# Adaptive-norm transformer layer with mLSTM heads, windowed attention and convolutional feed-forward

A Trainium2 kernel in Tile, and a series of changes to it. Each change is traced through the code, then its result is given.

The kernel normalizes 1024 tokens of 1024 channels, transposes them on TensorE, applies a modulated gain and shift, and keeps the result as `hi`/`lo` pairs in `hT` so that `mm3` can multiply with three products. Weight units pass through the tags `raw`, `hi` and `lo` with three slots each: a DMA fills `raw`, ScalarE copies `hi`, and a subtraction gives `lo`. `token_group` runs the token-major projections block by block and hands each PSUM bank to an evacuation function for gates, values, attention or output gates. `ml_head` then computes the four gated linear-attention heads, and the output projection and a feed-forward of seven block products follow. Semaphores come from tracked reads and writes of tiles; `order` adds placement edges only, `behind` adds synchronized ones, and `front` and `second` fix the code order on engines.

## The inputs

The reference program's inputs, by name, type and shape:

~~~text
x: float32 [1, 1024, 1024]
c: float32 [1, 1024]
w_ada: float32 [1, 1024, 6144]
b_ada: float32 [1, 6144]
pre_mix_g: float32 [1, 1024]
w_in: float32 [1, 1024, 2824]
ml_conv_w: float32 [1, 4, 1024]
ml_conv_b: float32 [1, 1024]
ml_i_b: float32 [1, 4]
ml_f_b: float32 [1, 4]
ml_norm_g: float32 [1, 4, 128]
attn_sinks: float32 [1, 8]
attn_norm_g: float32 [1, 512]
w_out: float32 [1, 1024, 1024]
post_mix_g: float32 [1, 1024]
pre_ffn_g: float32 [1, 1024]
w_up: float32 [1, 1024, 5632]
ffn_conv_w: float32 [1, 3, 5632]
ffn_conv_b: float32 [1, 5632]
w_down: float32 [1, 2816, 1024]
post_ffn_g: float32 [1, 1024]
~~~

## The kernel

This version passes the check below. Parts that the changes do not touch are left out, as marked.

~~~python
import math
from contextlib import ExitStack
import numpy as np
import concourse.bass as bass
import concourse.tile as tile
from concourse import mybir
from concourse._compat import with_exitstack
F32 = mybir.dt.float32
F32R = mybir.dt.float32r
AF = mybir.ActivationFunctionType
ALU = mybir.AluOpType
AX = mybir.AxisListType
PSUM = bass.MemoryType.PSUM
DRAM = bass.MemoryType.DRAM
P = 128
D = 1024
S = 1024
NB = S // P
KD = D // P
ML_H = 4
HD = 128
ATT_H = 8
DFF = 2816
NFF = DFF // P
EPS = 1e-6
NEG = -1e30
C_BADA = 0
C_PREMIX = C_BADA + 48
C_PREFFN = C_PREMIX + 8
C_POSTMIX = C_PREFFN + 8
C_POSTFFN = C_POSTMIX + 8
C_MIXG = C_POSTFFN + 8
C_MLCW = C_MIXG + 8
C_MLCB = C_MLCW + 32
C_FCW = C_MLCB + 8
C_FCB = C_FCW + 3 * 2 * NFF
NCOL = C_FCB + 2 * NFF
K_ID = 0
K_COS = K_ID + 128
K_SIN = K_COS + 256
NCONST = K_SIN + 256
VG = 264
VW = HD + 2
ATT0 = ML_H * VW
MIXC = ATT0 + 512
@with_exitstack
def layer_kernel(
# ... lines 48 to 51 left out
    c: bass.AP,
    ccol: bass.AP,
    w_vg: bass.AP,
    w_in: bass.AP,
# ... lines 56 to 61 left out
    out: bass.AP,
    dbg=None,
):
    nc = tc.nc
    V, A, G, T = nc.vector, nc.scalar, nc.gpsimd, nc.tensor
    def f(ap):
        return ap.bitcast(F32)
    def bc(ap, axis, shape):
        return ap.unsqueeze(axis).to_broadcast(shape)
    def split(hi, lo, src, eng=V):
        return A.copy(hi, src), eng.tensor_tensor(lo, src, f(hi), op=ALU.subtract)
    def mm3(ps, lh, ll, rh, rl, first, last):
        T.matmul(ps, lh, rh, start=first, stop=False)
        T.matmul(ps, lh, rl, start=False, stop=False)
        return T.matmul(ps, ll, rh, start=False, stop=last)
    def rstd_of(dst, ssq, n):
        G.tensor_scalar(dst, ssq, 1.0 / n, EPS, op0=ALU.mult, op1=ALU.add)
        G.tensor_tensor(dst, dst, neghalf[:, : dst.shape[1]], op=ALU.pow)
    cp = ctx.enter_context(tc.tile_pool(name="const", bufs=1))
    drp = ctx.enter_context(tc.tile_pool(name="scratch", bufs=1, space=DRAM))
    ident = cp.tile([P, P], F32, name="ident")
    cv = cp.tile([P, NCOL], F32, name="cv")
    rw = cp.tile([P, 16], F32, name="rw")
    ones = cp.tile([P, P], F32, name="ones")
    neghalf = cp.tile([P, 8], F32, name="neghalf")
    mod = cp.tile([P, 48], F32, name="mod")
    gains = cp.tile([P, 4, 8], F32, name="gains")
    nsink = cp.tile([P, 8], F32, name="nsink")
    g_mix, g_ffn, p_mix, p_ffn = (gains[:, i, :] for i in range(4))
    g_dram = drp.tile([2, D], F32, name="g_dram")
    u_dram = drp.tile([2, 32, P], F32, name="u_dram")
    x1_dram = drp.tile([S, D], F32, name="x1_dram")
    hp = ctx.enter_context(tc.tile_pool(name="hT", bufs=1))
    mixp = ctx.enter_context(tc.tile_pool(name="mix", bufs=1))
    wp = ctx.enter_context(tc.tile_pool(name="w", bufs=1))
    px = ctx.enter_context(tc.tile_pool(name="psum_x", bufs=1, space=PSUM))
    adap = tc.alloc_tile_pool(name="ada", bufs=1, side="right")
    py = tc.alloc_tile_pool(name="psum_y", bufs=1, space=PSUM)
    mm = lambda name: px.tile([P, 512], F32, tag="mm", bufs=2, name=name)
    pB = lambda name: px.tile([P, 512], F32, tag="B", bufs=2, name=name)
    pA = lambda name: py.tile([P, 512], F32, tag="A", bufs=2, name=name)
    pC = lambda name: py.tile([P, 512], F32, tag="C", bufs=2, name=name)
    def block_tile(b, name):
        return mixp.tile([P, MIXC], F32, tag=f"mix{b}", name=name)
    def transposed_pair(i, name):
        return tuple(hp.tile([P, KD, 512], F32R, tag=f"{part}{i}", name=f"{name}{part}{i}") for part in ("hi", "lo"))
    def w_raw(name):
        return wp.tile([P, 4 * VG], F32, tag="raw", bufs=3, name=name)
    def w_pair(name):
        return tuple(wp.tile([P, 4 * VG], F32R, tag=part, bufs=3, name=f"{name}{part}") for part in ("hi", "lo"))
    rests = {}
    def w_unit(src, w, name, engs=(V,), dst=None):
        raw = w_raw(f"{name}raw")
        nc.sync.dma_start(raw[:, :w], src)
        hi, lo = (dst or w_pair)(name)
        n = w // len(engs)
        for i, eng in enumerate(engs):
            s = slice(i * n, (i + 1) * n)
            rests[name] = split(hi[:, s], lo[:, s], raw[:, s], eng)[1]
        return hi, lo
    cb = adap.tile([P, D], F32, name="cb")
    ubk = adap.tile([P, 4 + S], F32, name="ubk")
    yp = tc.alloc_tile_pool(name="first_qk", bufs=1, side="right")
    ap0 = tc.alloc_tile_pool(name="start", bufs=1, side="right")
    xT = ap0.tile([P, KD, S], F32, name="xT")
    ch8, th8 = (ap0.tile([KD, P], F32, name=n) for n in ("ch8", "th8"))
    cc8, tc8 = (ap0.tile([P, KD], F32, name=n) for n in ("cc8", "tc8"))
    V.memset(ones, 1.0)
    V.memset(neghalf, -0.5)
    def ada_load(j, w):
        nc.sync.dma_start(w, w_ada[j * P : (j + 1) * P, :])
        return w
    def ada_sum(j, w):
        return V.scalar_tensor_tensor(w, w, 0.5, cb, op0=ALU.mult, op1=ALU.mult, accum_out=mod[:, j : j + 1])
    def behind(dma, mm_):
        tc.add_manual_dep(dma.ins, mm_.ins.name, mybir.DependencyInfo(mybir.DependencyClass.Sync, mybir.DependencyReason.DATA), reason="load in step")
    def order(later, earlier):
        tc.add_manual_dep(later.ins, earlier.ins.name, mybir.DependencyInfo(mybir.DependencyClass.NoSync, mybir.DependencyReason.DATA), reason="order")
    def mod_shift(part, k0, k1):
        s = slice(8 * part + k0, 8 * part + k1)
        V.tensor_tensor(mod[:, s], mod[:, s], cv[:, C_BADA + 8 * part + k0 : C_BADA + 8 * part + k1], op=ALU.add)
    def mod_gain(dst, part, base, k0, k1, plus):
        mod_shift(part, k0, k1)
        V.scalar_tensor_tensor(
            dst[:, k0:k1], mod[:, 8 * part + k0 : 8 * part + k1], plus,
            cv[:, base + k0 : base + k1], op0=ALU.add, op1=ALU.mult,
        )
    units = []
    NU = 22
    def ensure(n):
        while len(units) < min(n, NU):
            u = len(units)
            if u in (4, 5):
                units.append(w_unit(w_vg[u - 4], 4 * VG, f"w{u}"))
            else:
                units.append(w_unit(w_in[u if u < 4 else u - 2], 1024, f"w{u}"))
    front = tc.manual_schedule()
    front.__enter__()
    hT = [transposed_pair(i, "hT") for i in range(2)]
    ssq = cp.tile([P, NB], F32, name="ssq")
    rst = cp.tile([P, NB], F32, name="rst")
    gb = cp.tile([P, KD], F32, name="gb")
    xs = [block_tile(b, f"x{b}")[:, :D] for b in range(NB)]
    def x_load(b):
        nc.sync.dma_start(xs[b], x[b * P : (b + 1) * P, :])
    def ada_tile(i, j):
        i = i if i < 10 else (i - 10) ^ 1
        if i < 2:
            return ap0.tile([P, D], F32, tag=f"w{i}", name=f"ada{j}")
        return block_tile(i - 2, f"ada{j}")[:, :D]
    adas = {}
    def ada_pair(k, which=(0, 1)):
        for i in which:
            j = (8 + k, k)[i]
            adas[j] = ada_load(j, ada_tile(2 * k + i, j))
    first = []
    def first_load(u, i):
        if len(first) <= u:
            raw = w_raw(f"w{u}raw")
            units.append(w_pair(f"w{u}"))
            first.append((raw, *units[u]))
        c = slice(512 * i, 512 * (i + 1))
        nc.sync.dma_start(first[u][0][:, c], w_in[u][:, c])
    def first_split(u, i):
        raw, hi, lo = (t[:, 512 * i : 512 * (i + 1)] for t in first[u])
        return lambda: A.copy(hi, raw), lambda: V.tensor_tensor(lo, raw, f(hi), op=ALU.subtract)
    nc.scalar.dma_start(ch8, c.rearrange("o (k m) -> (o k) m", k=KD))
    nc.scalar.dma_start(cc8, ccol)
    x_load(0)
    nc.sync.dma_start(ident, consts[:, K_ID : K_ID + P])
    for b in range(1, 6):
        x_load(b)
    nc.sync.dma_start(cv, cols)
    ada_pair(0, (0,))
    x_load(6)
# ... lines 197 to 206 left out
    def x_square(b):
        A.activation(hT[1][1][:, 6:8, :], xs[b].rearrange("p (a b) -> p a b", a=2), AF.Square, accum_out=ssq[:, b : b + 1])
        rstd_of(rst[:, b : b + 1], ssq[:, b : b + 1], D)
    xps = {}
    def x_turn(b):
        V.tensor_scalar(xs[b], xs[b], rst[:, b : b + 1], None, op0=ALU.mult)
        for h in range(2):
            ps = xps[b, h] = (mm, pB)[h](f"xtp{b}")
            for i in range(4):
                T.transpose(ps[:, i * P : (i + 1) * P], xs[b][:, (4 * h + i) * P : (4 * h + i + 1) * P], ident)
    def x_evac(b, h, copy):
        copy(xT[:, 4 * h : 4 * h + 4, b * P : (b + 1) * P], xps[b, h].rearrange("p (a b) -> p a b", a=4))
    def shift_gain(k):
        c = slice(k, k + 1)
        V.tensor_tensor(mod[:, c], mod[:, c], cv[:, C_BADA + k : C_BADA + k + 1], op=ALU.add)
        V.scalar_tensor_tensor(g_mix[:, c], mod[:, 8 + k : 9 + k], cv[:, C_PREMIX + k : C_PREMIX + k + 1], gb[:, c], op0=ALU.mult, op1=ALU.add)
    def h_part(k, t):
        c = slice(k, k + 1)
        hk = xT[:, k, 512 * t : 512 * (t + 1)]
        hi, lo = (part[:, k, :] for part in hT[t])
        return (
            lambda: A.activation(hk, hk, AF.Identity, bias=mod[:, c], scale=g_mix[:, c]),
            lambda: V.tensor_scalar(hk, hk, g_mix[:, c], mod[:, c], op0=ALU.mult, op1=ALU.add),
            lambda: A.copy(hi, hk),
            lambda: V.tensor_tensor(lo, hk, f(hi), op=ALU.subtract),
        )
    C_, D_ = A.copy, V.tensor_copy
    x_square(0)
    A.activation(th8, ch8, AF.Tanh, scale=0.5)
    V.scalar_tensor_tensor(ch8, th8, 1.0, ch8, op0=ALU.add, op1=ALU.mult)
    A.activation(tc8, cc8, AF.Tanh, scale=0.5)
    V.scalar_tensor_tensor(cc8, tc8, 1.0, cc8, op0=ALU.add, op1=ALU.mult)
    V.tensor_scalar(cc8, cc8, 0.5, None, op0=ALU.mult)
    cbs = []
    for h in range(2):
        cbs.append((mm, pB)[h](f"cb{h}"))
        for i in range(4):
            k = 4 * h + i
            T.matmul(cbs[h][:, i * P : (i + 1) * P], ident[:KD, k : k + 1].to_broadcast([KD, P]), ch8, start=True, stop=True)
    x_turn(0)
    x_square(1)
    x_turn(1)
    x_square(2)
    for h in range(2):
        A.copy(cb[:, 512 * h : 512 * (h + 1)], cbs[h])
    x_evac(0, 1, D_)
    mps = []
    def ada_product(j):
        if not mps:
            mps.append(pA("mod0"))
        for k in range(KD):
            T.matmul(mps[0][:, j : j + 1], adas[j][:, k * P : (k + 1) * P], cc8[:, k : k + 1], start=k == 0, stop=k == KD - 1)
    for b in range(2, NB):
        x_turn(b)
        if b + 1 < NB:
            x_square(b + 1)
        x_evac(b - 2, 0, C_)
        x_evac(b - 1, 1, D_ if b < 6 else C_)
        if b == 5:
            V.scalar_tensor_tensor(gb, cv[:, C_BADA + 8 : C_BADA + 16], 1.0, cv[:, C_PREMIX : C_PREMIX + 8], op0=ALU.add, op1=ALU.mult)
            ada_product(8)
        if b == 6:
            ada_product(0)
    V.tensor_tensor(mod[:, 0:1], mps[0][:, 0:1], cv[:, C_BADA : C_BADA + 1], op=ALU.add)
    V.scalar_tensor_tensor(g_mix[:, 0:1], mps[0][:, 8:9], cv[:, C_PREMIX : C_PREMIX + 1], gb[:, 0:1], op0=ALU.mult, op1=ALU.add)
    h0, h1 = h_part(0, 0), h_part(0, 1)
    w0, w1 = first_split(0, 0), first_split(1, 0)
    h0[1]()
    w0[0]()
    h0[2]()
    w0[1]()
    h0[3]()
    x_evac(6, 0, C_)
    x_evac(7, 0, D_)
    w1[0]()
    w1[1]()
    h1[1]()
    h1[2]()
    h1[3]()
    x_evac(7, 1, C_)
    def ada_sums(k):
        for j in (8 + k, k):
            ada_sum(j, adas[j])
            yield
        shift_gain(k)
    for _ in ada_sums(1):
        pass
    def h_chunk(k):
        if k and k + 3 < KD:
            ada_pair(k + 3)
        sums = ada_sums(k + 2) if k + 2 < KD else iter(())
        if k + 1 < KD:
            for t in range(2):
                act, _, cast, rest = h_part(k + 1, t)
                act()
                cast()
                next(sums, None)
                rest()
        next(sums, None)
        if k == 0:
            for u in range(2):
                for do in first_split(u, 1):
                    do()
        ensure({1: 3, 3: 4}.get(k, 0))
    ada_left = list(range(16, 48))
    def ada_bg(pool, after=None):
        j = ada_left.pop(0)
        did = ada_sum(j, ada_load(j, pool.tile([P, D], F32, tag="w", bufs=2, name=f"ada{j}")))
        if after is not None:
            order(did, after)
    ends = {}
    def token_group(u, n, evac):
        (h0, l0), (h1, l1) = units[u], units[u + 1]
        uh = [h0[:, : 4 * n].rearrange("p (k n) -> p k n", k=4), h1[:, : 4 * n].rearrange("p (k n) -> p k n", k=4)]
        ul = [l0[:, : 4 * n].rearrange("p (k n) -> p k n", k=4), l1[:, : 4 * n].rearrange("p (k n) -> p k n", k=4)]
        pairs = [(b, h) for p in (0, NB - 2) for h in range(2) for b in (p, p + 1)]
        todo = pairs[:4] + [(b, h) for b in range(2, NB - 2) for h in range(2)] + pairs[4:]
        tiles = {}
        for b, h in todo:
            hi, lo = hT[b // 4]
            ts = slice((b % 4) * P, (b % 4 + 1) * P)
            if b not in tiles:
                tiles[b] = mm(f"tg{u}_{b}")
            ps = tiles[b]
            for k in range(4 * h, 4 * h + 4):
                ends[u, b] = mm3(ps[:, :n], hi[:, k, ts], lo[:, k, ts], uh[h][:, k % 4, :], ul[h][:, k % 4, :], k == 0, k == KD - 1)
            if h:
                evac(b, ps)
    pkv = [p(f"kv{i}") for i in range(2) for p in (pA, pC)]
    pv = [p(f"v{i}") for i in range(2) for p in (mm, pB)]
    def passes(k):
        if k == 0:
            return [(n, b) for t in range(2) for n in range(2) for b in range(4 * t, 4 * t + 4)]
        return [(n, b) for n in ((0, 1) if k < KD - 1 else (1, 0)) for b in range(NB)]
# ... lines 341 to 353 left out
    def mix_v(b):
        return mix[b][:, :ATT0].rearrange("p (h v) -> p h v", h=ML_H)
    def mix_chunk(b, k):
        return mix_v(b)[:, k, :HD] if k < ML_H else mix[b][:, ATT0 + (k - ML_H) * P : ATT0 + (k - ML_H + 1) * P]
    ap_ = tc.alloc_tile_pool(name="att", bufs=1, side="right")
    khi = ap_.tile([P, S], F32R, name="khi")
    klo = ap_.tile([P, S], F32R, name="klo")
    vat = ap_.tile([P, NB, 2, 65], F32, name="vat")
    G.memset(vat[:, :, :, 64:65], 1.0)
    trig = ap_.tile([P, 2, NB, 32], F32, name="trig")
    nc.scalar.dma_start(trig.rearrange("p t b f -> p (t b f)"), consts[:, K_COS:])
    cos, sin = trig[:, 0], trig[:, 1]
    gates = cp.tile([P, 64], F32, name="gates")
    def rope(dst, src, b, nh):
        cb_ = cos[:, b, :].unsqueeze(1).unsqueeze(1).to_broadcast([P, nh, 2, 32])
        sb_ = sin[:, b, :].unsqueeze(1).to_broadcast([P, nh, 32])
        ta = ap_.tile([P, 256], F32, tag="ra", bufs=2, name=f"ra{b}_{nh}")
        tb = ap_.tile([P, 256], F32, tag="rb", bufs=2, name=f"rb{b}_{nh}")
        ta = ta[:, : nh * 64].rearrange("p (h t f) -> p h t f", h=nh, t=2)
        tb = tb[:, : nh * 64].rearrange("p (h t f) -> p h t f", h=nh, t=2)
        V.tensor_tensor(ta, src, cb_, op=ALU.mult)
        V.tensor_tensor(tb[:, :, 0, :], src[:, :, 1, :], sb_, op=ALU.mult)
        V.tensor_tensor(tb[:, :, 1, :], src[:, :, 0, :], sb_, op=ALU.mult)
        G.tensor_tensor(dst[:, :, 0, :], ta[:, :, 0, :], tb[:, :, 0, :], op=ALU.subtract)
        G.tensor_tensor(dst[:, :, 1, :], ta[:, :, 1, :], tb[:, :, 1, :], op=ALU.add)
    krs = {}
    def k_turn(b):
        ps = pkv[b // 2][:, 256 * (b % 2) : 256 * (b % 2 + 1)]
        kr = krs[b] = ap_.tile([P, 256], F32, tag="qr", bufs=2, name=f"kr{b}")
        rope(kr[:, :P].rearrange("p (h t f) -> p h t f", h=2, t=2),
             ps[:, :P].rearrange("p (h t f) -> p h t f", h=2, t=2), b, 2)
        A.copy(vat[:, b, :, :64], ps[:, P : 2 * P].rearrange("p (v d) -> p v d", v=2))
    def k_split(b):
        pk = pB(f"pk{b}")
        T.transpose(pk[:, :P], krs[b][:, :P], ident)
        ts = slice(b * P, (b + 1) * P)
        split(khi[:, ts], klo[:, ts], pk[:, :P])
    later = ap_.tile([P, P], F32, name="later")
    G.memset(later, 1.0)
    G.affine_select(later, later, pattern=[[1, P]], compare_op=ALU.is_ge, fill=0.0, base=-1, channel_multiplier=-1)
    rsta = cp.tile([P, NB], F32, name="rsta")
    marks = []
    def att_front(gi, b, ps):
        qr = ap_.tile([P, 256], F32, tag="qr", bufs=2, name=f"qr{gi}_{b}")
# ... lines 398 to 402 left out
        qhi = ap_.tile([P, 256], F32R, tag="qhi", bufs=2, name=f"qhi{gi}_{b}")
        qlo = ap_.tile([P, 256], F32R, tag="qlo", bufs=2, name=f"qlo{gi}_{b}")
        A.activation(qhi, pq[:, :256], AF.Copy, scale=0.125)
        marks.append(V.scalar_tensor_tensor(qlo, pq[:, :256], 0.125, f(qhi), op0=ALU.mult, op1=ALU.subtract))
        ngm = ap_.tile([P, 4], F32, tag="ngm", bufs=3, name=f"ngm{gi}_{b}")
        mx = ap_.tile([P, 4], F32, tag="mx", bufs=3, name=f"mx{gi}_{b}")
        es = ap_.tile([P, 4], F32, tag="es", bufs=4, name=f"es{gi}_{b}")
        sinks = rw[:, 8:16].rearrange("p (v j) -> p j v", v=2)[:, 2 * gi : 2 * gi + 2, :]
        nsk = nsink.rearrange("p (v j) -> p j v", v=2)[:, 2 * gi : 2 * gi + 2, :]
        sm = ap_.tile([P, 4, P], F32, tag="sm", bufs=4, name=f"sm{gi}_{b}")
        kn = P if b == 0 else 2 * P
        ks = slice((b + 1) * P - kn, (b + 1) * P)
        pss = [pA(f"s{gi}_{b}_{v}")[:, : 2 * kn].rearrange("p (j k) -> p j k", j=2) for v in range(2)]
        for i in range(2):
            for n, (qt, kt) in enumerate(((qhi, khi), (qhi, klo), (qlo, khi))):
# ... lines 418 to 421 left out
        for v in range(2):
            si = smv[:, v]
            if b == 0:
                A.copy(si, pss[v])
                G.affine_select(si, si, pattern=[[0, 2], [-1, P]], compare_op=ALU.is_ge, fill=NEG, base=0, channel_multiplier=1)
            else:
                A.copy(si, pss[v][:, :, P:])
                V.copy_predicated(si, bc(later.bitcast(mybir.dt.uint32), 1, [P, 2, P]), pss[v][:, :, :P])
        V.tensor_reduce(mx, sm, axis=AX.X, op=ALU.max)
        V.scalar_tensor_tensor(ngm.rearrange("p (j v) -> p j v", v=2), mx.rearrange("p (j v) -> p j v", v=2), -1.0, nsk, op0=ALU.mult, op1=ALU.min)
        for i in range(4):
            A.activation(sm[:, i, :], sm[:, i, :], AF.Exp, bias=ngm[:, i : i + 1])
# ... lines 434 to 436 left out
    def att_back(gi, b, sm, den):
# ... lines 438 to 440 left out
        pT = ap_.tile([P, 4, P], F32, tag="pT", bufs=4, name=f"pT{gi}_{b}")
        A.copy(pT, pt)
        pTs = [(pT, vat[:, max(b - 1, 0)])]
        if b:
            pN = ap_.tile([P, 4, P], F32, tag="pT", bufs=4, name=f"pN{gi}_{b}")
            G.affine_select(pN, pT, pattern=[[0, 4], [1, P]], compare_op=ALU.is_ge, fill=0.0, base=0, channel_multiplier=-1)
            G.affine_select(pT, pT, pattern=[[0, 4], [-1, P]], compare_op=ALU.is_ge, fill=0.0, base=-1, channel_multiplier=1)
            pTs.insert(0, (pN, vat[:, b]))
        po = pC(f"po{gi}_{b}")[:, :260].rearrange("p (j v d) -> p j v d", j=2, v=2)
# ... lines 450 to 460 left out
        if gi == 1:
            sq = ap_.tile([P, 4, P], F32, tag="sm", bufs=4, name=f"asq{b}")
# ... lines 463 to 465 left out
    def v_evac(b, p, ps):
        A.activation(mix_v(b)[:, 2 * p : 2 * p + 2, :HD], ps.rearrange("p (h v) -> p h v", h=2), AF.Copy, scale=vscale)
    second = tc.manual_schedule(engines={mybir.EngineType.DVE})
    second.__enter__()
    ensure(6)
    for b in range(NB):
        v_evac(b, 1, pv[b // 2][:, 256 * (b % 2) : 256 * (b % 2 + 1)])
    def v_gates(b, ps):
        v_evac(b, 0, ps[:, :256])
        A.copy(gates.rearrange("p (g b) -> p g b", g=8)[:, :, b], ps[:, 256:264])
        if b + 2 < NB:
            k_turn(b + 2)
        k_split(b)
        if b == 6:
            ensure(8)
        ada_bg(ap_)
        if b == 3:
            ensure(7)
    for b in range(NB):
        G.memset(mix_v(b)[:, :, HD : HD + 1], vscale)
    k_turn(0)
    k_turn(1)
    token_group(4, VG, v_gates)
    V.tensor_tensor(gates.rearrange("p (g b) -> p g b", g=8), gates.rearrange("p (g b) -> p g b", g=8), bc(rw[:, 0:8], 2, [P, 8, NB]), op=ALU.add)
    ensure(8)
    second.__exit__(None, None, None)
    rows_ = []
    def att_group(u, gi):
        pending = []
        def ev(b, ps):
            pending.append((gi, b, *att_front(gi, b, ps)))
            for _ in range(1 + gi):
                ada_bg(ap_, marks[-1])
            if len(pending) > 2:
                att_back(*pending.pop(0))
            if gi == 1 and b == 3:
                rows_.extend(gates_rows())
            if gi == 1 and b == 7:
                gates_columns(*rows_)
        token_group(u, 256, ev)
        while pending:
            att_back(*pending.pop(0))
    att_group(6, 0)
    gcol = cp.tile([P, 4, 32], F32, name="gcol")
    gt_ = yp.tile([P, D], F32, tag="yk", name="gate_rows")
    R = 32
    cut = lambda i, n, r=R: gt_[:r, i : i + n]
    gi_ = gates[:, 0:32]
    gf_ = gates[:, 32:64]
    tA = cut(0, 32, P)
    tB = cut(32, 32, P)
    tC = cut(64, 32, P)
    order(V.scalar_tensor_tensor(tA, gf_, -1.0, gf_, op0=ALU.mult, op1=ALU.min), marks[5])
    A.activation(tA, tA, AF.Exp)
    V.tensor_scalar(tB, tA, 2.0, None, op0=ALU.add)
    V.reciprocal(tB, tB)
    V.tensor_tensor(tA, tA, tB, op=ALU.mult)
    V.tensor_tensor(tB, tA, tA, op=ALU.mult)
    V.tensor_scalar(tC, tB, 1.0 / 17.0, None, op0=ALU.mult)
    for n in (15, 13, 11, 9, 7, 5, 3):
        V.scalar_tensor_tensor(tC, tC, 1.0 / n, tB, op0=ALU.add, op1=ALU.mult)
    V.scalar_tensor_tensor(tC, tC, 1.0, tA, op0=ALU.add, op1=ALU.mult)
    V.tensor_scalar(tA, gf_, 0.0, None, op0=ALU.min)
    V.scalar_tensor_tensor(tC, tC, -2.0, tA, op0=ALU.mult, op1=ALU.add)
    def gates_rows():
        pg = pC("pg")
        order(T.transpose(pg[:32, 0:P], gi_, ident), ends[8, 3])
        T.transpose(pg[:32, P : 2 * P], tC, ident)
        irow = cut(96, P)
# ... lines 535 to 542 left out
        V.tensor_tensor(arow, irow, brow, op=ALU.subtract)
        V.tensor_tensor_scan(crow, arow, arow, NEG, op0=ALU.max, op1=ALU.max)
        t1 = cut(736, R)
        t2 = cut(768, R)
# ... lines 547 to 555 left out
        for h in range(ML_H):
            V.tensor_tensor_scan(
                mrow[0:1, 8 * h + 1 : 8 * h + 8], t3[0:1, 8 * h : 8 * h + 7], t2[0:1, 8 * h : 8 * h + 7], 0.0,
                op0=ALU.max, op1=ALU.add,
            )
        V.transpose(mcol, mrow)
        mprev = mcol[:, 0:1]
        V.tensor_scalar(urow, crow, mprev, -1.0, op0=ALU.max, op1=ALU.mult)
        A.activation(erow, urow, AF.Exp, bias=mprev)
        for i, r in enumerate((urow, erow)):
# ... lines 566 to 573 left out
    def gates_columns(arow, frow, wrow, t1, t2, t3, mprev):
        pg2 = pC("pg2")
        for i, r in enumerate((arow, frow, wrow)):
            turned = T.transpose(pg2[:, 32 * i : 32 * i + 32], r, ident[:R, :R])
            if i == 0:
                order(turned, ends[8, 7])
        V.tensor_scalar(t2, ident[:R, :R], t1[:, 0:1], None, op0=ALU.mult)
        T.matmul(pg2[:, 96:128], ones[:R, :], t2, start=True, stop=True)
        V.tensor_copy(gcol, pg2[:, 0:128].rearrange("p (a b) -> p a b", a=4))
    a_c, fl_c, ws_c, dec_c = (gcol[:, i, :] for i in range(4))
    ensure(10)
    order(rests["w8"], marks[2])
    att_group(8, 1)
    ap_.release()
    lp = tc.alloc_tile_pool(name="ml", bufs=1, side="right")
    def conv_chunk(u, ch, name):
        hi, lo = units[u]
        hi = hi[:, :1024].rearrange("p (k n) -> p k n", k=8)
        lo = lo[:, :1024].rearrange("p (k n) -> p k n", k=8)
        kind, h = name[0], ch % 4
        if kind == "q":
            ub = wp.tile([P, 4 + S], F32, tag="ub", bufs=1, name=f"ub{name}")
        else:
            ub = ubk if h % 2 == 0 else lp.tile([P, 4 + S], F32, tag="ubk", name=f"ub{name}")
        V.memset(ub[:, 0:4], 0.0)
        for t in range(2):
            ps = mm(f"cv{name}_{t}")
            for k in range(KD):
                mm3(ps, hi[:, k, :], lo[:, k, :], hT[t][0][:, k, :], hT[t][1][:, k, :], k == 0, k == KD - 1)
            A.copy(ub[:, 4 + 512 * t : 4 + 512 * (t + 1)], ps)
        y = (yp, lp)[h % 2].tile([P, S], F32, tag=f"y{kind}", name=f"y{name}")
        w = lambda i: cv[:, C_MLCW + 4 * ch + i : C_MLCW + 4 * ch + i + 1]
        A.activation(y, ub[:, 4 : 4 + S], AF.Identity, bias=cv[:, C_MLCB + ch : C_MLCB + ch + 1], scale=w(3))
        for i in range(3):
            V.scalar_tensor_tensor(y, ub[:, 1 + i : 1 + i + S], w(i), y, op0=ALU.mult, op1=ALU.add)
        z = ub[:, 4 : 4 + S]
        A.activation(z, y, AF.Tanh, scale=0.5)
        V.scalar_tensor_tensor(y, z, 1.0, y, op0=ALU.add, op1=ALU.mult)
        return y
    def ml_head(h, q, k):
        ub = lp.tile([P, 2, NB, P], F32, tag="U", bufs=2, name=f"U{h}")
        nc.sync.dma_start(
            ub.rearrange("p i a b -> p i (a b)"),
            u_dram[:, 8 * h : 8 * h + 8, :].rearrange("i a b -> i (a b)").unsqueeze(0).to_broadcast([P, 2, S]),
        )
        G.affine_select(ub[:, 0], ub[:, 0], pattern=[[0, NB], [1, P]], compare_op=ALU.is_ge, fill=NEG, base=0, channel_multiplier=-1)
        sums = lp.tile([P, 8], F32, tag="sums", bufs=2, name=f"sums{h}")
        tmp = lp.tile([P, 8], F32, tag="mtmp", bufs=2, name=f"mtmp{h}")
        Cst = None
        for g in range(2):
            cs = slice(8 * h + 4 * g, 8 * h + 4 * g + 4)
            us, es = (ub[:, i, 4 * g : 4 * g + 4, :] for i in range(2))
            dm = lp.tile([P, 4, P], F32, tag="dm", bufs=2, name=f"dm{h}_{g}")
            for i in range(4):
                c = 8 * h + 4 * g + i
                A.activation(dm[:, i, :], us[:, i, :], AF.Exp, bias=a_c[:, c : c + 1])
            qw = lp.tile([P, 4, P], F32, tag="qw", bufs=2, name=f"qw{h}_{g}")
            G.tensor_tensor(qw, es, q[:, 512 * g : 512 * (g + 1)].rearrange("p (a b) -> p a b", a=4), op=ALU.mult)
            pS = pA(f"mS{h}_{g}")
            pK = pB(f"mK{h}_{g}")
            for i in range(4):
                bs = slice((4 * g + i) * P, (4 * g + i + 1) * P)
                T.matmul(pS[:, i * P : (i + 1) * P], k[:, bs], q[:, bs], start=True, stop=True)
                T.transpose(pK[:, i * P : (i + 1) * P], k[:, bs], ident)
            sq = lp.tile([P, 4, P], F32, tag="sq", bufs=2, name=f"sq{h}_{g}")
            V.tensor_tensor(sq, pS.rearrange("p (a b) -> p a b", a=4), dm, op=ALU.mult)
            kw = lp.tile([P, 4, P], F32, tag="kw", bufs=2, name=f"kw{h}_{g}")
            V.tensor_tensor(kw, pK.rearrange("p (a b) -> p a b", a=4), bc(ws_c[:, cs], 2, [P, 4, P]), op=ALU.mult)
            for i in range(4):
                b = 4 * g + i
# ... lines 644 to 648 left out
                if b < NB - 1:
                    st = pB(f"st{h}_{b}")
                    T.matmul(st[:, : HD + 1], kw[:, i, :], v, start=True, stop=True)
                    Cn = lp.tile([P, 130], F32, tag="C", bufs=3, name=f"C{h}_{b}")
                    if b == 0:
                        V.tensor_copy(Cn[:, : HD + 1], st[:, : HD + 1])
                    else:
                        V.scalar_tensor_tensor(Cn[:, : HD + 1], Cst, dec_c[:, 8 * h + b : 8 * h + b + 1], st[:, : HD + 1], op0=ALU.mult, op1=ALU.add)
                    Cst = Cn[:, : HD + 1]
                A.copy(mix_v(b)[:, h, : HD + 1], tot[:, : HD + 1])
                de = mix_v(b)[:, h, HD : HD + 1]
                V.scalar_tensor_tensor(tmp[:, b : b + 1], de, -1.0, de, op0=ALU.mult, op1=ALU.max)
                jk = lp.tile([P, P], F32, tag="jk", bufs=1, name=f"jk{h}_{b}")
                A.activation(jk, tot[:, :HD], AF.Square, accum_out=sums[:, b : b + 1])
            gs = slice(4 * g, 4 * g + 4)
            tm, sm = tmp[:, gs], sums[:, gs]
            V.tensor_tensor(tm, tm, fl_c[:, cs], op=ALU.max)
            V.reciprocal(tm, tm)
            V.tensor_tensor(sm, sm, tm, op=ALU.mult)
            V.tensor_tensor(sm, sm, tm, op=ALU.mult)
            rstd_of(sm, sm, HD)
            V.scalar_tensor_tensor(tm, sm, 0.5, tm, op0=ALU.mult, op1=ALU.mult)
            for b in range(4 * g, 4 * g + 4):
                G.tensor_scalar(mix_chunk(b, h), mix_chunk(b, h), tmp[:, b : b + 1], 0.0, op0=ALU.mult, op1=ALU.add)
    def o_group(u, p):
        def ev(b, ps):
            g3 = ps[:, :256].rearrange("p (h v) -> p h v", h=2)
            A.activation(g3, g3, AF.Tanh, scale=0.5)
            ms = mix_v(b)[:, 2 * p : 2 * p + 2, :HD]
            V.scalar_tensor_tensor(ms, g3, 1.0, ms, op0=ALU.add, op1=ALU.mult)
        token_group(u, 256, ev)
    u = 10
    for h in range(ML_H):
        ensure(u + 2)
        q = conv_chunk(u, h, f"q{h}")
        u += 1
        ensure(u + 2)
        k = conv_chunk(u, 4 + h, f"k{h}")
        u += 1
# ... lines 688 to 692 left out
    op = tc.alloc_tile_pool(name="wout", bufs=1, side="right")
# ... lines 694 to 699 left out
    prow = op.tile([8, 2, P], F32, name="prow")
# ... lines 701 to 703 left out
    for i in range(2):
        nc.sync.dma_start(g_dram[i : i + 1, :].rearrange("o (k c) -> (o k) c", k=KD), prow[:, i, :])
    def row_broadcast(i, name, after=None):
        t = wp.tile([P, 4 + S], F32, tag="ub", name=name)[:, :D]
        dma = nc.sync.dma_start(t, g_dram[i : i + 1, :].to_broadcast([P, D]))
        if after is not None:
            behind(dma, after)
        return t
    g1b = row_broadcast(0, "g1b")
    ensure(u + 3)
    o_group(u, 0)
    ensure(u + 4)
    wo = []
    for k in range(KD):
        raw = w_raw(f"woraw{k}")
        nc.sync.dma_start(raw[:, :D], w_out[k * P : (k + 1) * P, :])
        wo.append([op.tile([P, D], F32R, name=f"wo{part}{k}") for part in ("hi", "lo")])
        split(*wo[k], raw[:, :D], G if k % 2 == 0 else V)
    o_group(u + 2, 1)
    py = tc.alloc_tile_pool(name="psum_z", bufs=1, space=PSUM)
    pU = lambda name: py.tile([P, D], F32, tag="u", bufs=2, name=name)
    halves = [slice(512 * h, 512 * (h + 1)) for h in range(2)]
    ssb = cp.tile([P, 2, NB], F32, name="ssb")
    rsb = cp.tile([P, 2, NB], F32, name="rsb")
    def pair_tile(pool, tag, name):
        return pool.tile([P, 2, 4, 512], F32R, tag=tag, name=name)
    A11, A12 = pair_tile(hp, "hi0", "A11"), pair_tile(hp, "lo0", "A12")
    F = [hp.tile([P, KD, 512], F32, tag=tag, name=f"F{i}") for i, tag in enumerate(("hi1", "lo1"))]
# ... lines 732 to 744 left out
    EARLY = 4
# ... lines 746 to 750 left out
    def w_slot(n, name):
# ... lines 752 to 755 left out
        else:
            i = (n - 2 * EARLY - 5) % 7
            if i in (1, 3, 5, 6):
                if "l" not in wslots:
                    wslots["l"] = hp.tile([P, 4, 2, 512], F32R, tag="lo1", name="wl")
                return wslots["l"][:, (1, 3, 5, 6).index(i)]
            tag = "hi"
        return wp.tile([P, 4 * VG], F32R, tag=tag, bufs=3, name=name)[:, :D].rearrange("p (a b) -> p a b", a=2)
    def up_raw(j, v, when=0):
        if (j, v, when) not in raws:
            raws[j, v, when] = w_raw(f"fu{j}_{v}_{when}")[:, :D]
            nc.sync.dma_start(raws[j, v, when], w_up[2 * j + v])
        return raws[j, v, when]
    def up_tees(j):
        if j not in tees:
            g, v = up_raw(j, 0), up_raw(j, 1)
            t12, t34 = (mixp.tile([P, MIXC], F32, tag=f"mix{3 + i}", name=f"T{j}_{i}") for i in range(2))
            t = [t12[:, :512], t12[:, 512:D], t34[:, :512], t34[:, 512:D]]
            b11, b21, b12, b22 = g[:, :512], g[:, 512:], v[:, :512], v[:, 512:]
            V.tensor_tensor(t[0], b12, b11, op=ALU.subtract)
            V.tensor_tensor(t[1], b22, t[0], op=ALU.subtract)
            V.tensor_tensor(t[2], b22, b12, op=ALU.subtract)
            V.tensor_tensor(t[3], b21, t[1], op=ALU.subtract)
            tees[j] = t
        return tees[j]
# ... lines 781 to 795 left out
    def half_tiles(tag, name):
        t = mixp.tile([P, MIXC], F32, tag=tag, name=name)
        return t[:, :512], t[:, 512:D]
    PAIR = (("mix1", "mix2"), ("mix5", "mix6"), ("mix3", "mix4"), ("mix1", "mix2"))
    def pair_sums(b):
        ts = slice(b * P, (b + 1) * P)
        f11, f12, f21, f22 = F[0][:, :4, ts], F[0][:, 4:, ts], F[1][:, :4, ts], F[1][:, 4:, ts]
        s1, s2, s3, s4 = (t.rearrange("p (a b) -> p a b", a=4) for i in PAIR[b] for t in half_tiles(i, f"s{i}_{b}"))
        V.tensor_tensor(s1, f21, f22, op=ALU.add)
        V.tensor_tensor(s2, s1, f11, op=ALU.subtract)
        V.tensor_tensor(s3, f11, f21, op=ALU.subtract)
        V.tensor_tensor(s4, f12, s2, op=ALU.subtract)
        return s1, s2, s3, s4
    def rstd(dst, ssq):
        V.tensor_scalar(dst, ssq, 1.0 / D, EPS, op0=ALU.mult, op1=ALU.add)
        G.tensor_tensor(dst, dst, neghalf[:, :1], op=ALU.pow)
# ... lines 812 to 857 left out
    sp = tc.alloc_tile_pool(name="sums", bufs=1, side="right")
    S1, S2, S3, S4 = (pair_tile(sp, f"S{i}", f"S{i}") for i in (1, 2, 3, 4))
    def pair_split(b):
        ts = slice(b * P, (b + 1) * P)
        for s, dst in zip(sums[b], (S1, S2, S3, S4)):
            cast, rest = split(dst[:, 0, :, ts], dst[:, 1, :, ts], s)
            if b == 0:
                order(cast, splits[2 * EARLY - 1][0])
                order(rest, splits[2 * EARLY - 1][1])
    left = {1: A11, 2: A12, 3: S4, 5: S1, 6: S2, 7: S3}
    hist = []
    def up_product(ps, j, i, first, last):
        fensure(flat.index((j, i)) + 6)
        w, a = wq[j, i], left[i]
        for k in range(4):
            ks = slice(k * P, (k + 1) * P)
            st, en = first and k == 0, last and k == 3
            T.matmul(ps, w[:, 0, ks], a[:, 0, k, :], start=st, stop=False, skip_group_check=True)
            T.matmul(ps, w[:, 0, ks], a[:, 1, k, :], start=False, stop=False, skip_group_check=True)
            ends = T.matmul(ps, w[:, 1, ks], a[:, 0, k, :], start=False, stop=en, skip_group_check=True)
        hist.append(ends)
    def conv3(src, ch, t):
        w = lambda i: cv[:, C_FCW + 3 * ch + i : C_FCW + 3 * ch + i + 1]
        A.activation(t, src, AF.Identity, bias=cv[:, C_FCB + ch : C_FCB + ch + 1], scale=w(2))
        for tap in (1, 0):
            sh = 2 - tap
            V.scalar_tensor_tensor(t[:, sh:], src[:, : S - sh], w(tap), t[:, sh:], op0=ALU.mult, op1=ALU.add)
    NP = 11
    a_dram = drp.tile([7, NP, P, 512], F32, name="a_dram")
    PLANE = {1: 0, 7: 1, 2: 2, 4: 3, 5: 4, 6: 5, 3: 6}
    aT = {}
    def ff_tile(tag, name):
        pool, kw = (wp, dict(bufs=1)) if tag == "ub" else (wp, dict(bufs=3)) if tag == "lo" else (mixp, {})
        n = {"ub": 4 + S, "lo": 4 * VG}.get(tag, MIXC)
        return pool.tile([P, n], F32, tag=tag, name=name, **kw)[:, :D]
    gate_c = {}
    def up_early(j):
        ps = pB(f"e{j}")
        ug = ff_tile(("mix0", "ub", "lo", "lo")[j], f"ug{j}")
        up_product(ps, j, 1, True, True)
        A.copy(ug[:, 512:], ps)
        up_product(ps, j, 2, False, True)
        A.copy(ug[:, :512], ps)
        gate_c[j] = ug
# ... lines 902 to 958 left out
    dp = tc.alloc_tile_pool(name="down", bufs=1, side="right")
    STREAM = AHEAD = 5
    rb = {}
    HOME = {5: "hi0", 6: "hi0", 7: "lo0", 8: "lo0", 0: "hi1", 1: "hi1"}
    def resident(r):
        if r not in rb:
            if r in HOME:
                mates = [q for q in HOME if HOME[q] == HOME[r]]
                t = hp.tile([P, 2, 4, 512], F32, tag=HOME[r], name=f"rb{r}")
                rb.update({q: t[:, n] for n, q in enumerate(mates)})
            else:
                rb[r] = dp.tile([P, 4, 512], F32, name=f"rb{r}")
        return rb[r]
    def w_quarter(dst, r, q):
        c = 2 * r + q // 2
        behind(nc.sync.dma_start(dst, w_down[c * P : (c + 1) * P, halves[q % 2]]), hist[-9 if len(uq) < 2 else -6 if len(uq) < AHEAD else -1])
    units = [(i, r) for i in (1, 2, 5, 6, 7, 3, 4) for r in range(NP)]
    uq, araw = {}, {}
    def d_slot(name):
        n = len(uq) * 2 + (name[0] == "B")
        i = n % 10
        if i >= 6:
            return wslots["l"][:, i - 6]
        return wp.tile([P, 4 * VG], F32R, tag=("hi", "lo")[i % 2], bufs=3, name=name)[:, :D].rearrange("p (a b) -> p a b", a=2)
# ... lines 983 to 1013 left out
    def densure(n):
        for at in range(len(uq), min(n, len(units))):
            i, r = units[at]
            a, w = d_source(i, r)
            pair = []
            for part, src in (("A", a), ("B", w)):
                t = d_slot(f"{part}{i}_{r}")
                split(t[:, 0], t[:, 1], src)
                pair.append(t)
            uq[i, r] = pair
    def d_unit(ps, i, r, first, last, tbs):
        a, w = uq[i, r]
        for tb in tbs:
            ts = slice(tb * P, (tb + 1) * P)
            T.matmul(ps[tb], a[:, 0, ts], w[:, 0], start=first and r == 0, stop=False, skip_group_check=True)
            T.matmul(ps[tb], a[:, 0, ts], w[:, 1], start=False, stop=False, skip_group_check=True)
            ends = T.matmul(ps[tb], a[:, 1, ts], w[:, 0], start=False, stop=last and r == NP - 1, skip_group_check=True)
        hist.append(ends)
    def d_product(ps, i, first, n=NP):
        for r in range(n):
            densure(units.index((i, r)) + AHEAD)
            d_unit(ps, i, r, first, True, range(4))
    def d_banks(name):
        u = pU(f"{name}u")
        return [mm(f"{name}0"), pB(f"{name}1"), u[:, :512], u[:, 512:]]
    X = d_banks("dx")
# ... lines 1040 to 1043 left out
    Z = d_banks("dz")
    d_product(Z, 2, True)
    y0 = [dp.tile([P, D], F32, name=f"y0_{tb}") for tb in range(4)]
    c22 = [dp.tile([P, 512], F32, name=f"c22_{tb}") for tb in range(4)]
    for tb in range(4):
        V.tensor_tensor(y0[tb][:, :512], sn[tb], Z[tb], op=ALU.add)
    Y = Z
# ... lines 1051 to 1070 left out
    TAIL = 4
# ... lines 1072 to 1101 left out
def _constants():
    k = np.zeros((P, NCONST), np.float32)
    k[:, K_ID : K_ID + P] = np.eye(P, dtype=np.float32)
    half = 32
    inv = (10000.0 ** (-np.arange(half) / half)).astype(np.float32)
    ang = np.arange(S, dtype=np.float32)[:, None] * inv[None, :]
    for base, fn in ((K_COS, np.cos), (K_SIN, np.sin)):
        t = fn(ang.astype(np.float64)).astype(np.float32).reshape(NB, P, half)
        k[:, base : base + NB * half] = t.transpose(1, 0, 2).reshape(P, NB * half)
    return k
def _columns(v):
    return v.reshape(-1, P).T
# ... lines 1114 to 1166 left out
def kernel(**inputs):
# ... lines 1168 to 1171 left out
    for name, a in _layout(inputs).items():
        a = np.ascontiguousarray(a)
        arrays[f"in_{name}_dram"] = a
        args.append(nc.dram_tensor(f"in_{name}_dram", a.shape, mybir.dt.from_np(a.dtype), kind="ExternalInput").ap())
    args.append(nc.dram_tensor("out_dram", (S, D), F32, kind="ExternalOutput").ap())
# ... lines 1177 to 1181 left out
~~~

## The check

Each version is built for the chip and then run in the instruction-level simulator with its race detector on. The run must end, and the outputs must be finite and agree with the reference within bounds. A version can fail by a data race (a PSUM bank conflict among them), a semaphore race, a deadlock, NaN or inf, wrong values, a read of memory that it has not written, or a refusal by the build. The simulator fills memory that was never written with NaN and refuses most reads of bytes that still belong to an earlier tile. Tile gives a tile its slot at its first write; tiles of one tag take their slots in the order in which the code first writes them, while other ready work may be reordered; a deadlock over slots is found when the kernel is built.

## Change 1, to the kernel above

This one passes the check and is taken as given; some later changes start from it.

~~~diff
--- before.py
+++ after.py
@@ -582,7 +582,6 @@
         V.tensor_copy(gcol, pg2[:, 0:128].rearrange("p (a b) -> p a b", a=4))
     a_c, fl_c, ws_c, dec_c = (gcol[:, i, :] for i in range(4))
     ensure(10)
-    order(rests["w8"], marks[2])
     att_group(8, 1)
     ap_.release()
     lp = tc.alloc_tile_pool(name="ml", bufs=1, side="right")
~~~

## Change 2, on top of change 1

~~~diff
--- before.py
+++ after.py
@@ -109,7 +109,6 @@
         return wp.tile([P, 4 * VG], F32, tag="raw", bufs=3, name=name)
     def w_pair(name):
         return tuple(wp.tile([P, 4 * VG], F32R, tag=part, bufs=3, name=f"{name}{part}") for part in ("hi", "lo"))
-    rests = {}
     def w_unit(src, w, name, engs=(V,), dst=None):
         raw = w_raw(f"{name}raw")
         nc.sync.dma_start(raw[:, :w], src)
@@ -117,7 +116,7 @@
         n = w // len(engs)
         for i, eng in enumerate(engs):
             s = slice(i * n, (i + 1) * n)
-            rests[name] = split(hi[:, s], lo[:, s], raw[:, s], eng)[1]
+            split(hi[:, s], lo[:, s], raw[:, s], eng)
         return hi, lo
     cb = adap.tile([P, D], F32, name="cb")
     ubk = adap.tile([P, 4 + S], F32, name="ubk")
@@ -476,8 +475,6 @@
         if b + 2 < NB:
             k_turn(b + 2)
         k_split(b)
-        if b == 6:
-            ensure(8)
         ada_bg(ap_)
         if b == 3:
             ensure(7)
@@ -515,7 +512,7 @@
     tA = cut(0, 32, P)
     tB = cut(32, 32, P)
     tC = cut(64, 32, P)
-    order(V.scalar_tensor_tensor(tA, gf_, -1.0, gf_, op0=ALU.mult, op1=ALU.min), marks[5])
+    V.scalar_tensor_tensor(tA, gf_, -1.0, gf_, op0=ALU.mult, op1=ALU.min)
     A.activation(tA, tA, AF.Exp)
     V.tensor_scalar(tB, tA, 2.0, None, op0=ALU.add)
     V.reciprocal(tB, tB)
@@ -615,7 +612,6 @@
             ub.rearrange("p i a b -> p i (a b)"),
             u_dram[:, 8 * h : 8 * h + 8, :].rearrange("i a b -> i (a b)").unsqueeze(0).to_broadcast([P, 2, S]),
         )
-        G.affine_select(ub[:, 0], ub[:, 0], pattern=[[0, NB], [1, P]], compare_op=ALU.is_ge, fill=NEG, base=0, channel_multiplier=-1)
         sums = lp.tile([P, 8], F32, tag="sums", bufs=2, name=f"sums{h}")
         tmp = lp.tile([P, 8], F32, tag="mtmp", bufs=2, name=f"mtmp{h}")
         Cst = None
@@ -626,6 +622,7 @@
             for i in range(4):
                 c = 8 * h + 4 * g + i
                 A.activation(dm[:, i, :], us[:, i, :], AF.Exp, bias=a_c[:, c : c + 1])
+            G.affine_select(dm, dm, pattern=[[0, 4], [1, P]], compare_op=ALU.is_ge, fill=0.0, base=0, channel_multiplier=-1)
             qw = lp.tile([P, 4, P], F32, tag="qw", bufs=2, name=f"qw{h}_{g}")
             G.tensor_tensor(qw, es, q[:, 512 * g : 512 * (g + 1)].rearrange("p (a b) -> p a b", a=4), op=ALU.mult)
             pS = pA(f"mS{h}_{g}")
~~~

The change drops `rests`, the `ensure(8)` at `b == 6` and the `order` on `tA`, and masks `dm` with 0.0 after `Exp` instead of `ub` with `NEG` before it. Two things are to be checked: whether the masked `dm` is exactly zero even where the unmasked `Exp` overflows, and whether `w7` gets its slots without a circular wait under `second`.

`affine_select` on `dm` keeps `t - s >= 0` and writes 0.0 elsewhere, so its result is exactly zero for s > t. Before it, however, `A.activation(dm[:, i, :], us[:, i, :], AF.Exp, ...)` now runs on unmasked blocks of `U{h}`. Its exponent is `a_c` at key s minus the larger of `crow` at query t and `mprev`. `crow` is the running maximum of `arow` up to t, so it bounds only keys s <= t.

`tC` is the log-sigmoid of the forget gate, and `arow` is `irow - brow`; for these exponents to be decayed key weights, `brow` accumulates `tC`. From t = 0 to s = 127 `arow` thus climbs by 127 terms, 0.693 each at a zero gate: 88.0, with input-gate differences on top. fp32 Exp ends at 88.72, so, unless `mprev` or open forget gates hold the exponent down, corner elements become inf, first in `U0`. The check refuses inf. On a chip the select would overwrite these elements before any reader.

For `w7`, `ensure(8)` still follows `token_group(4, VG, v_gates)`. It takes the slot of `w4`, whose readers all come earlier, so nothing circles there.

Verdict: it produces NaN or inf.

Result: the version produced NaN or inf.

~~~text
NonfiniteError: dt.float32@U0_3028_set+128:[[2048, 128], [1, 128]]_acted has 14 nonfinite elements, 0.08544921875%
~~~

## Change 3, on top of change 1

~~~diff
--- before.py
+++ after.py
@@ -109,7 +109,6 @@
         return wp.tile([P, 4 * VG], F32, tag="raw", bufs=3, name=name)
     def w_pair(name):
         return tuple(wp.tile([P, 4 * VG], F32R, tag=part, bufs=3, name=f"{name}{part}") for part in ("hi", "lo"))
-    rests = {}
     def w_unit(src, w, name, engs=(V,), dst=None):
         raw = w_raw(f"{name}raw")
         nc.sync.dma_start(raw[:, :w], src)
@@ -117,7 +116,7 @@
         n = w // len(engs)
         for i, eng in enumerate(engs):
             s = slice(i * n, (i + 1) * n)
-            rests[name] = split(hi[:, s], lo[:, s], raw[:, s], eng)[1]
+            split(hi[:, s], lo[:, s], raw[:, s], eng)
         return hi, lo
     cb = adap.tile([P, D], F32, name="cb")
     ubk = adap.tile([P, 4 + S], F32, name="ubk")
@@ -476,8 +475,6 @@
         if b + 2 < NB:
             k_turn(b + 2)
         k_split(b)
-        if b == 6:
-            ensure(8)
         ada_bg(ap_)
         if b == 3:
             ensure(7)
@@ -515,7 +512,7 @@
     tA = cut(0, 32, P)
     tB = cut(32, 32, P)
     tC = cut(64, 32, P)
-    order(V.scalar_tensor_tensor(tA, gf_, -1.0, gf_, op0=ALU.mult, op1=ALU.min), marks[5])
+    V.scalar_tensor_tensor(tA, gf_, -1.0, gf_, op0=ALU.mult, op1=ALU.min)
     A.activation(tA, tA, AF.Exp)
     V.tensor_scalar(tB, tA, 2.0, None, op0=ALU.add)
     V.reciprocal(tB, tB)
~~~

The change drops `rests`, leaves unit `w7` to the `ensure(8)` after `token_group(4, VG, v_gates)`, and removes the `order` of the first `tA` instruction behind `marks[5]`. Two things are to be checked: whether `w7` obtains its `raw`, `hi` and `lo` slots without a circular wait under `second`, and whether the `tA` chain still follows the final write of `gates` through tracked dependencies.

`ensure(8)` still stands after `token_group(4, VG, v_gates)` and before `second.__exit__`, so `units[7]` exists when `att_group(6, 0)` asks for it. Its subtraction now sits in the fixed DVE order behind the addition into `gates`. With three slots per tag, `w5` and `w6` hold two and `w7` takes that of `w4`. `w4` serves only the `h = 0` halves, the last for block 7; that block's `mm` bank, one of two, is freed by the ScalarE copies of `v_gates(5)`. The `raw` slot is freed by `w4`'s own split. No DVE instruction ahead of the subtraction reads `w7`, so every wait points backward.

`gates` is filled by eight ScalarE copies, one per block, and the bias is added in place by a Vector instruction inside `second`. The first `tA` instruction reads `gf_`, which is `gates[:, 32:64]`: a tracked read after that write, so it is ordered behind it. The deleted edge to `marks[5]` was `NoSync` and concerned a `qlo` tile. The later `tA`, `tB` and `tC` steps follow one another through reads of `gt_`, so the chain keeps its order.

Verdict: it passes the check.

Result: the version passed the check.

## Change 4, on top of change 3

~~~diff
--- before.py
+++ after.py
@@ -185,7 +185,6 @@
         raw, hi, lo = (t[:, 512 * i : 512 * (i + 1)] for t in first[u])
         return lambda: A.copy(hi, raw), lambda: V.tensor_tensor(lo, raw, f(hi), op=ALU.subtract)
     nc.scalar.dma_start(ch8, c.rearrange("o (k m) -> (o k) m", k=KD))
-    nc.scalar.dma_start(cc8, ccol)
     x_load(0)
     nc.sync.dma_start(ident, consts[:, K_ID : K_ID + P])
     for b in range(1, 6):
@@ -233,9 +232,6 @@
     x_square(0)
     A.activation(th8, ch8, AF.Tanh, scale=0.5)
     V.scalar_tensor_tensor(ch8, th8, 1.0, ch8, op0=ALU.add, op1=ALU.mult)
-    A.activation(tc8, cc8, AF.Tanh, scale=0.5)
-    V.scalar_tensor_tensor(cc8, tc8, 1.0, cc8, op0=ALU.add, op1=ALU.mult)
-    V.tensor_scalar(cc8, cc8, 0.5, None, op0=ALU.mult)
     cbs = []
     for h in range(2):
         cbs.append((mm, pB)[h](f"cb{h}"))
@@ -249,25 +245,18 @@
     for h in range(2):
         A.copy(cb[:, 512 * h : 512 * (h + 1)], cbs[h])
     x_evac(0, 1, D_)
-    mps = []
-    def ada_product(j):
-        if not mps:
-            mps.append(pA("mod0"))
-        for k in range(KD):
-            T.matmul(mps[0][:, j : j + 1], adas[j][:, k * P : (k + 1) * P], cc8[:, k : k + 1], start=k == 0, stop=k == KD - 1)
     for b in range(2, NB):
         x_turn(b)
         if b + 1 < NB:
             x_square(b + 1)
         x_evac(b - 2, 0, C_)
-        x_evac(b - 1, 1, D_ if b < 6 else C_)
+        x_evac(b - 1, 1, D_)
         if b == 5:
             V.scalar_tensor_tensor(gb, cv[:, C_BADA + 8 : C_BADA + 16], 1.0, cv[:, C_PREMIX : C_PREMIX + 8], op0=ALU.add, op1=ALU.mult)
-            ada_product(8)
+            ada_sum(8, adas[8])
         if b == 6:
-            ada_product(0)
-    V.tensor_tensor(mod[:, 0:1], mps[0][:, 0:1], cv[:, C_BADA : C_BADA + 1], op=ALU.add)
-    V.scalar_tensor_tensor(g_mix[:, 0:1], mps[0][:, 8:9], cv[:, C_PREMIX : C_PREMIX + 1], gb[:, 0:1], op0=ALU.mult, op1=ALU.add)
+            ada_sum(0, adas[0])
+            shift_gain(0)
     h0, h1 = h_part(0, 0), h_part(0, 1)
     w0, w1 = first_split(0, 0), first_split(1, 0)
     h0[1]()
~~~

The change computes modulation columns 0 and 8 with `ada_sum` and `shift_gain(0)` instead of `ada_product`, drops the `cc8` work, and moves two `x_evac` copies to the Vector engine. Two things are to be checked: whether blocks 0 and 8 of `w_ada` are laid out for `ada_sum`'s free-dimension sum against `cb`, and whether the fixed order under `front` contains no circular wait.

`ada_product(j)` passes `adas[j][:, k * P : (k + 1) * P]` as `lhsT` and `cc8[:, k : k + 1]` as `rhs`. By the Trainium skill's page on TensorE, a matmul is `lhsT.T @ rhs`, so partitions are contracted: partition p of blocks 0 and 8 is an input channel and column `k * P + m` belongs to output channel m. `ada_sum` contracts the free dimension instead, against `cb`, which holds `ch8` row k in columns `k * P` onward on every partition. It needs output channels on partitions.

The diff leaves the host arrays as they were. `ada_sum(0, adas[0])` therefore puts into `mod[p, 0]` the sum of W[m, 128k+p] times c[128k+m], where W[p, 128k+m] is needed: each 128×128 sub-block is used transposed. Column 8 goes wrong alike. `shift_gain(0)` leaves column 0 in `mod` as the shift and carries column 8 into `g_mix`, and `h_part(0, t)` applies both to channels 0 to 127 of all 1024 tokens.

Under `front`, `cb` is copied before the loop, and at b = 6 and 7 `x_evac(b - 1, 1, D_)` waits for transposes whose `pB` bank an earlier Vector copy freed, behind transposes whose `mm` bank an earlier ScalarE copy freed. `ada_sum` waits for the same loads as `ada_product` did at the same places. No circle forms; the run ends with wrong outputs.

Verdict: it gives wrong values.

Result: the version gave wrong values.

~~~text
output 0 (1, 1024, 1024): relative error 4.665e-01 (under 2e-2 is asked for); farthest at (0, 791, 249): -5.500726222991943 for 5.187904357910156
~~~
